# A change to a kernel

A Trainium2 kernel in raw Bass. Each change is traced through the code before it is run; then its result is given, and at the end why.

## The inputs

From the reference program:

~~~python
D_MODEL = 1024
BATCH = 1
SEQ = 512
DEPTH = 2
GRID_W = 64
N_MEM = 256
EPS = 1e-6
POOL_WIDTH = D_MODEL // 2
POOL_GROUPS = 4
POOL_GROUP_W = POOL_WIDTH // POOL_GROUPS
POOL_WINDOWS = (2, 4, 8, 16)
MLA_HEADS = 8
MLA_NOPE = 64
MLA_ROPE = 32
MLA_V = 64
MLA_QK = MLA_NOPE + MLA_ROPE
Q_LORA = D_MODEL // 4
KV_LORA = D_MODEL // 8
ROPE_THETA = 10000.0
Q_BLOCK = 128
W_IN_EVEN = POOL_WIDTH + Q_LORA + KV_LORA + MLA_ROPE
MIX_EVEN = POOL_WIDTH + MLA_HEADS * MLA_V
NA_HEADS = 16
NA_HEAD_DIM = 64
NA_KH = 8
NA_KW = 16
NA_WIDTH = NA_HEADS * NA_HEAD_DIM
MEM_HEADS = 4
MEM_HEAD_DIM = D_MODEL // MEM_HEADS
D_FF = 4 * D_MODEL
CTX_LEN = 256
N_RET_HEADS = 4
RET_HEAD_DIM = 128
N_GLA_HEADS = 4
GLA_KEY_DIM = 64
GLA_VAL_DIM = 128
GLA_GATE_RANK = 16
GLA_GATE_NORM = 16.0
D_FF_2 = 4 * D_MODEL
CHUNK = 64
ROPE_BASE = 10000.0
LN2 = 0.6931471805599453
RET_W = N_RET_HEADS * RET_HEAD_DIM
GLA_K = N_GLA_HEADS * GLA_KEY_DIM
GLA_V = N_GLA_HEADS * GLA_VAL_DIM
MIX_W = RET_W + GLA_V
def setup_inputs(seed=0):
    out = dict(first_inputs(seed))
    for name, value in second_inputs(seed + 1).items():
        if name != "x":
            out[name + "_2"] = value
    return out
def setup_inputs(seed=0):
    import zlib
    import numpy as np
    out = dict(_drawn_inputs(seed))
    spreads = {}
    factors = {'mix_norm_g': 4.163,
     'xattn_norm_g': 8.0,
     'mem_q_g': 8.0,
     'mem_tok_norm_g': 8.0,
     'mem_k_g': 8.0,
     'pool_scale': 4.696,
     'q_lora_g': 8.0,
     'kv_lora_g': 8.0,
     'mla_q_g': 8.0,
     'mla_k_g': 8.0,
     'na_q_g': 8.0,
     'na_k_g': 8.0,
     'na_rpb': 7.082,
     'ctx_2': 2.776,
     'norm1_g_2': 8.0,
     'gla_gate_b_2': 8.0,
     'gla_norm_g_2': 28.604,
     'norm2_g_2': 8.0,
     'final_g_2': 7.203}
    for name, (base, spread) in spreads.items():
        noise = np.random.default_rng([zlib.crc32(name.encode()), seed]).standard_normal(out[name].shape)
        drawn = base * np.exp(spread * noise) if base else spread * noise
        out[name] = jnp.asarray(drawn.astype(out[name].dtype))
    for name, factor in factors.items():
        out[name] = (out[name] * factor).astype(out[name].dtype)
    return out
~~~

## The kernel

This version passes the check below. Parts that the changes do not touch are left out, as marked.

~~~python
from contextlib import ExitStack
import concourse.bass as bass
import numpy as np
from concourse import mybir
F = mybir.dt.float32
R = mybir.dt.float32r
ALU = mybir.AluOpType
ACT = mybir.ActivationFunctionType
AX = mybir.AxisListType.X
EPS = 1e-6
S, C, D = 512, 256, 1024
NEG = -1.0e30
XR = 1408
XOFF = 640
VECS = [("mix_g0", 8), ("mix_g1", 8), ("xat_g0", 8), ("xat_g1", 8), ("ff_g0", 8), ("ff_g1", 8),
        ("mq_g0", 2), ("mq_g1", 2), ("mt_g", 8), ("mk_g", 2), ("pool_s", 4), ("ql_g", 2), ("kvl_g", 1),
        ("mlaq_g", 1), ("mlak_g", 1), ("naq_g", 1), ("nak_g", 1), ("n1_g0", 8), ("n1_g1", 8),
        ("n2_g0", 8), ("n2_g1", 8), ("gla_g0", 1), ("gla_g1", 1), ("fin_g", 8), ("decay", 16),
        ("ada_b0", 48), ("ada_b1", 48), ("cvec", 16)]
VOFF, VN = {}, 0
for _n, _w in VECS:
    VOFF[_n] = VN
    VN += _w
CSTS = [("ident", 128), ("ones", 128), ("blk64", 128), ("perm2d", 128), ("perm96", 128),
        ("LE", 128), ("GE", 128), ("GT", 128), ("LT", 128), ("namask", 64)]
COFF, CN = {}, 0
# ... lines 27 to 29 left out
class Engine:
    def __init__(self, sem):
        self.sem, self.n, self.queue, self.seen = sem, 0, [], {}
    def wait(self, *tokens):
        for t in tokens:
            if t is None:
                continue
            if isinstance(t, list):
                self.wait(*t)
                continue
            sem, value = t
            if self.seen.get(id(sem), 0) < value:
                self.seen[id(sem)] = value
                self.queue.append((None, sem, value))
    def __call__(self, fn, *tokens, inc=True):
        self.wait(*tokens)
        self.queue.append((fn, self.sem if inc else None, 1))
        if inc:
            self.n += 1
            return (self.sem, self.n)
        return None
    def last(self):
        return (self.sem, self.n)
    def emit(self, eng):
        for fn, sem, value in self.queue:
            if fn is None:
                eng.wait_ge(sem, value)
            else:
                ins = fn(eng)
                if sem is not None:
                    ins.then_inc(sem, value)
class Loader(Engine):
    def __init__(self):
        super().__init__(None)
        self.count = {}
    def load(self, sem, dst, src, *tokens):
        self.wait(*tokens)
        self.queue.append((lambda e, d=dst, s=src: e.dma_start(d, s), sem, 16))
        self.count[id(sem)] = self.count.get(id(sem), 0) + 16
        return (sem, self.count[id(sem)])
class Ring:
    def __init__(self, bufs):
        self.bufs, self.free, self.i = bufs, [[] for _ in bufs], -1
    def next(self):
        self.i = (self.i + 1) % len(self.bufs)
        return self.i, self.bufs[self.i], self.free[self.i]
def rows(ap):
    return ap.rearrange("(k p) n -> p k n", p=128)
MARKS = []
NPE = [0]
def program(nc, A, out):
    def mark(n):
        MARKS.append((n, sum(1 for q in pe.queue if q[0] is not None)))
    ctx = ExitStack()
    def sem(name):
        return ctx.enter_context(nc.semaphore(name))
    s_pe, s_act, s_dve = sem("s_pe"), sem("s_act"), sem("s_dve")
# ... lines 87 to 96 left out
    def place(shape, dt=F, offset=None):
        names[0] += 1
        n = int(np.prod(shape[1:])) * 4
        if offset is None:
            offset, at[0] = at[0], at[0] + (n + 31) // 32 * 32
        assert offset + n <= end, (shape, offset, n, end)
        return nc.alloc_sbuf_tensor_at(f"t{names[0]}", shape, dt, offset=offset)
    class Area:
        def __init__(self, base):
            self.at = base
        def __call__(self, shape, dt=F):
            t = place(shape, dt, self.at)
            self.at += (int(np.prod(shape[1:])) * 4 + 31) // 32 * 32
            return t
    X = place([128, 8, S])
    Y = place([128, 4096])
    CX = Y[:, 0:2048].rearrange("p (k t) -> p k t", k=8)
    memK = Y[:, 0:2048].rearrange("p (k t) -> p k t", k=8)
    memV = Y[:, 2048:4096].rearrange("p (i n) -> p i n", i=2)
    STG = [place([128, 2048]) for _ in range(2)]
    HL = [place([128, 2, 2048], R) for _ in range(2)]
    CST = place([128, CN])
    VEC = place([128, VN])
    MOD = [place([128, 48, 2]) for _ in range(2)]
    GM = place([128, 4, 8])
    SC = place([128, 16, 2])
    SIL = place([128, 8, 2])
    LG = place([128, 48])
    SQ = Ring([place([128, S]) for _ in range(2)])
    RS = Ring([place([128, S]) for _ in range(2)])
    TMP = Ring([place([128, S]) for _ in range(2)])
    ST4 = Ring([place([128, 4]) for _ in range(8)])
    DYN = at[0]
    HRoff = DYN
    HR = place([128, 2, 8, S + C], R, DYN)
# ... lines 132 to 134 left out
    P = [ctx.enter_context(nc.psum_tensor(f"ps{i}", [128, 512], F)) for i in range(8)]
    bf = [[] for _ in range(8)]
    def cst(name, rows_=128, cols=None):
        o = COFF[name]
        w = dict(CSTS)[name] if cols is None else cols
        return CST[0:rows_, o:o + w]
    def vec(name, i=0, n=1, rows_=128):
        o = VOFF[name] + i
        return VEC[0:rows_, o:o + n]
    cur = {"HR": HR}
    def barrier(*engines):
        every = [e.last() for e in (pe, act, dve) if e.n]
        for e in engines or (pe, act, dve, sp, pl):
            e.wait(*every)
    misc = {}
    groups = [0]
    def load(dst, src, *tokens, s=None, new=False):
        if new:
            groups[0] += 1
            misc["group"] = sem(f"s_load{groups[0]}")
        return sp.load(misc["group"] if s is None else s, dst, src, *tokens)
    plan = []
    def p_cols(name, w, c0s):
        for c0 in c0s:
            plan.append((rows(w)[:, :, c0:c0 + 256], 8, 256))
    def p_ff(w1, w2):
        def one(lst):
            for b in lst:
                plan.append(b)
        def f1(j):
            one([(rows(w1)[:, :, 512 * j + 256 * b:512 * j + 256 * b + 256], 8, 256) for b in range(2)])
        def f2(j):
            one([(rows(w2)[:, 4 * j:4 * j + 4, 512 * b:512 * b + 512], 4, 512) for b in range(2)])
# ... lines 168 to 190 left out
        def __init__(self):
            self.dmas, self.convs, self.takes = 0, 0, 0
            self.held = None
            self.landed, self.freed, self.ready = {}, {}, {}
            self.done = {}
# ... lines 196 to 223 left out
        def take(self):
            i = self.takes
            self.takes += 1
            c = i
            self.pump(c + 1)
            _, kc, n = plan[i]
            hl = HL[c % 2]
            self.cur = c
            return [hl[:, a, :].rearrange("p (k n) -> p k n", k=kc) for a in range(2)], self.ready[i]
        def give(self, token):
            self.done[self.cur] = token
    W = Stream()
    def mm(o, l, r, start, stop, *tokens, inc=False):
        return pe(lambda e: e.matmul(o, l, r, start=start, stop=stop, skip_group_check=True), *tokens, inc=inc)
    def tr(o, i, *tokens, inc=False, n=128):
        return pe(lambda e: e.transpose(o, i, cst("ident", n, n)), *tokens, inc=inc)
    def a_fn(o, i, f, *tokens, **kw):
        return act(lambda e: e.activation(o, i, f, **kw), *tokens)
    def exp_ln_tables():
        act.queue.append((lambda e: e.preload_act_table_set("natural_log_exp_and_others"), None, 0))
    def d_tt(o, a, b, op, *tokens):
        return dve(lambda e: e.tensor_tensor(o, a, b, op), *tokens)
    def d_ts(o, a, s1, s2, op0, op1, *tokens):
        return dve(lambda e: e.tensor_scalar(o, a, s1, s2, op0, op1), *tokens) if op1 is not None else \
            dve(lambda e: e.tensor_scalar(o, a, s1, None, op0), *tokens)
    def d_stt(o, a, s1, b, op0, op1, *tokens):
        return dve(lambda e: e.scalar_tensor_tensor(out=o, in0=a, scalar=s1, in1=b, op0=op0, op1=op1), *tokens)
    def d_cp(o, a, *tokens):
        return dve(lambda e: e.tensor_copy(o, a), *tokens)
    def split(hi, lo, src, *tokens):
        t = a_fn(hi, src, ACT.Copy, *tokens)
        u = d_tt(lo, src, hi.bitcast(F), ALU.subtract, t, *tokens)
        return [t, u]
    def rstds_begin(items, inv_n, rows_):
        res = []
        for ss, t in items:
            i, buf, free = RS.next()
            res.append([ss, i, buf[0:rows_, 0:ss.shape[-1]], t, free])
        for x in res:
            x[3] = d_ts(x[0], x[0], inv_n, EPS, ALU.mult, ALU.add, x[3])
        for x in res:
            x[3] = a_fn(x[2], x[0], ACT.Ln, x[3], x[4])
        for x in res:
            x[3] = a_fn(x[2], x[2], ACT.Exp, x[3], scale=-0.5)
        return res
    def rstds_end(res):
        for x in res:
            x[3] = d_stt(x[0], x[2], -0.5, x[0], ALU.mult, ALU.mult, x[3])
            x[3] = d_tt(x[0], x[0], x[2], ALU.mult, x[3])
            x[3] = d_stt(x[2], x[0], 1.5, x[2], ALU.add, ALU.mult, x[3])
        return [(i, o, t, t) for (_, i, o, t, _) in res]
    def rstds(items, inv_n, rows_):
        return rstds_end(rstds_begin(items, inv_n, rows_))
    def rstd(ss, n, inv_n, rows_, tss):
        return rstds([(ss, tss)], inv_n, rows_)[0]
    def sumsq(srcs, ones_, bank, off, n, rows_, tokens):
        o = P[bank][0:rows_, off:off + n]
        for j, s_ in enumerate(srcs):
            i, sq, free = SQ.next()
            t = a_fn(sq[0:rows_, 0:n], s_, ACT.Square, free, tokens)
            last = j == len(srcs) - 1
            t = mm(o, ones_, sq[0:rows_, 0:n], j == 0, last, t, bf[bank] if j == 0 else None, inc=True)
            SQ.free[i] = [t]
        return o, t
# ... lines 288 to 317 left out
                def rest(v=v, hi=hi, lo=lo, u=u, j=j, k=k, sh=None if shift is None else shift(k)):
                    if sh is None:
                        w = d_tt(lo, v, hi.bitcast(F), ALU.subtract, u)
                    else:
                        w = d_stt(lo, v, sh, hi.bitcast(F), ALU.add, ALU.subtract, u)
                    TMP.free[j] = [u, w]
                    th[k] += [u, w]
# ... lines 325 to 330 left out
    def gather(seg, src, n, tok):
        ring = (SQ, TMP)[seg]
        i, b, free = ring.next()
        t = a_fn(b[:, 0:n], src, ACT.Square, tok, free)
        ring.free[i] = [t]
        pending.append((seg, b[:, 0:n], n, ring, i, t))
    def flush_gathered():
        for (seg, v, n, ring, i, t) in pending:
            k, _ = gathered.get(seg, (0, None))
            t = mm(P[6 + seg][:, 0:n], cst("ones"), v, k == 0, k == 7, t, bf[6 + seg] if k == 0 else None, inc=True)
            ring.free[i] = [t]
            gathered[seg] = (k + 1, t)
        pending.clear()
    def taken(seg):
        flush_gathered()
        k, t = gathered.pop(seg)
        assert k == 8
        return 6 + seg, P[6 + seg][:, 0:(S, C)[seg]], t
    side = []
    def tick():
        while side:
            try:
                next(side[0])
                return
            except StopIteration:
                side.pop(0)
    def finish_side(g=None):
        while side and (g is None or g in side):
            tick()
    def later(g):
        side.append(g)
        return g
# ... lines 363 to 451 left out
    def cp(o, i, *tokens, scale=None, who=None):
        tog[0] ^= 1
        if tog[0] if who is None else who:
            if scale is not None:
                return a_fn(o, i, ACT.Copy, *tokens, scale=scale)
            return a_fn(o, i, ACT.Copy, *tokens)
        if scale is not None:
            return d_ts(o, i, scale, None, ALU.mult, None, *tokens)
        return d_cp(o, i, *tokens)
    class Modulation:
        def __init__(self, l, bufs, accs):
            self.l, self.bufs, self.at, self.landed, self.freed = l, bufs, 0, {}, {}
            self.accs = accs
            self.load(0)
            self.load(1)
        def load(self, b):
            if b < 24:
                dst = self.bufs[b % 2][:, :].rearrange("p (k n) -> p k n", k=8)
                self.landed[b] = pl.load(s_ada[b % 2], dst, rows(A["ada_w_2"][self.l])[:, :, 256 * b:256 * b + 256],
                                         self.freed.get(b - 2))
# ... lines 472 to 502 left out
    def feed_forward(segs, th, upd, ada=None):
        T = S + C if ada is None else S
        ar = Area(DYN + 2 * 8 * T * 4)
        HID = Ring([ar([128, 2, 4, T], R) for _ in range(2)])
# ... lines 507 to 509 left out
        def raws():
            if mod is not None:
                mod.step()
# ... lines 513 to 515 left out
            def evac(m, views, t):
                rd = []
                for (pv, t0, n) in views:
                    x, tb, fr = TMP.next()
                    v = tb[:, 0:n]
                    u = a_fn(v, pv, ACT.Relu, t, fr)
                    rd.append(u)
                    u = a_fn(v, v, ACT.Square, u)
                    w = split(hid[:, 0, m, t0:t0 + n], hid[:, 1, m, t0:t0 + n], v, u, free)
                    TMP.free[x] = w
                    done[m] += w
                return rd
# ... lines 528 to 531 left out
        def f2(j):
            i, hid, done = slots[j]
            for b in range(2):
                lin_block(hid, list(range(4)), segs, upd(j == 7), 512, done, m0=4 * b)
                HID.free[i] = [pe.last()]
                raws()
# ... lines 538 to 580 left out
                def divide(s_=s_, st=st, k=k, t=t, nrm=nrm):
                    t = dve(lambda e, a=st[:, 3:4], b=st[:, 2:3]: e.reciprocal(a, b), t)
                    t = d_ts(s_, s_, st[:, 3:4], None, ALU.mult, None, t)
                    ST4.free[k] = [t]
                    nrm.append(t)
# ... lines 586 to 640 left out
    def head_norm(srcs, n, ones_, inv_n, rows_, gains, dsts, tok, res, bank=6):
# ... lines 642 to 655 left out
    def rotate(x, n, perm, rows_, cos, sin, tok, bank=7):
        o = P[bank][0:rows_, 0:n]
        t = mm(o, perm, x, True, True, tok, bf[bank], inc=True)
        j, tb, fr = TMP.next()
        v = tb[0:rows_, 0:n]
        t1 = d_tt(v, o, sin, ALU.mult, t, fr, tok)
        bf[bank] = [t1]
        t2 = d_tt(x, x, cos, ALU.mult, t)
        t3 = d_tt(x, x, v, ALU.add, t1, t2)
        TMP.free[j] = [t3]
        return t3
    def add_x(segs_dst, scale=None):
        def update(last):
            def evac(m, views, t):
                rd = []
                for si, (pv, t0, n) in enumerate(views):
                    dst = segs_dst[si][:, m, :]
                    if scale is None:
                        u = d_tt(dst, pv, dst, ALU.add, t, xt[0])
                    else:
                        u = d_stt(dst, pv, scale(m, si), dst, ALU.mult, ALU.add, t, xt[0])
                    if last:
                        gather(si, dst, n, u)
                    rd.append(u)
                return rd
# ... lines 681 to 684 left out
    both = [(0, S), (S, C)]
    t_c = load(CST[:, :], A["cst"], new=True)
    ar = Area(D1)
    XIN = [ar([128, D]) for _ in range(4)]
    MIN = [ar([128, D]) for _ in range(2)]
    MT = ar([128, 8, C])
# ... lines 691 to 697 left out
    def transpose_in(tiles, dst):
        n = 128 * len(tiles)
        ts = []
        for k in range(8):
            bk = k % 4
            for i, tl in enumerate(tiles):
                t = tr(P[bk][:, 128 * i:128 * i + 128], tl[:, 128 * k:128 * k + 128],
                       bf[bk] if i == 0 else None, inc=i == len(tiles) - 1)
            u = cp(dst[:, k, :], P[bk][:, 0:n], t)
            bf[bk] = [u]
            ts.append(u)
        return ts
# ... lines 710 to 713 left out
    misc["sil"] = a_fn(SIL[:, :, :], vec("cvec", 0, 16).rearrange("p (k c) -> p k c", c=2), ACT.Silu)
    exp_ln_tables()
    dc = vec("decay", 0, 16)
    t = a_fn(LG[:, 0:16], dc, ACT.Exp)
    t1 = d_ts(LG[:, 16:32], LG[:, 0:16], -1.0, 1.0, ALU.mult, ALU.add, t)
    t2 = a_fn(LG[:, 32:48], LG[:, 16:32], ACT.Ln, t1)
    t = d_stt(LG[:, 0:16], LG[:, 16:32], -1.0, LG[:, 0:16], ALU.add, ALU.add, t1)
    t = dve(lambda e: e.reciprocal(LG[:, 16:32], LG[:, 16:32]), t, t2)
    t = d_tt(LG[:, 0:16], LG[:, 0:16], LG[:, 16:32], ALU.mult, t)
    t = d_tt(LG[:, 0:16], LG[:, 32:48], LG[:, 0:16], ALU.subtract, t, t2)
    for l in range(2):
        t = d_ts(LG[:, 8 * l + 4:8 * l + 8], LG[:, 8 * l + 4:8 * l + 8], -1.0, None, ALU.mult, None, t)
    misc["lg"] = t
    def transposes_of_x():
        pe.wait(t_x2)
        xt[0] = []
        for k in range(8):
            bk = 6 + k % 2
            for i in range(4):
                t = tr(P[bk][:, 128 * i:128 * i + 128], XIN[i][:, 128 * k:128 * k + 128],
                       bf[bk] if i == 0 else None, inc=i == 3)
            u = cp(X[:, k, :], P[bk][:, :], t)
            bf[bk] = [u]
            xt[0].append(u)
            if k % 2:
                yield
    later(transposes_of_x())
    ZB = place([128, 128], F, D1 + 60000)
    tz = dve(lambda e: e.memset(ZB[0:1, :], 0.0))
    n_rpb = 16 * 64 * 465
    t = load(A["bounce"][0:128].rearrange("(a n) -> a n", a=1), ZB[0:1, :], tz, s=s_bounce)
    t = load(A["bounce"][128 + n_rpb:256 + n_rpb].rearrange("(a n) -> a n", a=1), ZB[0:1, :], tz, s=s_bounce)
    for h in range(0, 16, 4):
        t = load(A["bounce"][128 + 29760 * h:128 + 29760 * (h + 4)].rearrange("(h c n) -> h c n", h=4, c=64),
                 bass.AP(A["na_rpb"].tensor, 465 * h, [[465, 4], [0, 64], [1, 465]]), s=s_bounce)
    misc["bounce"] = t
    mark('memkv')
    memt, memn = [], []
    def squares_of_x():
        for k in range(0, 8, 2):
            sq = []
            for kk in (k, k + 1):
                i, b, free = SQ.next()
                sq.append((i, b, a_fn(b[:, :], X[:, kk, :], ACT.Square, free, xt[0])))
            yield
            for j, (i, b, t) in enumerate(sq):
                t = mm(P[7][:, :], cst("ones"), b[:, :], k + j == 0, k + j == 7, t, bf[7] if k + j == 0 else None,
                       inc=True)
                SQ.free[i] = [t]
        misc["x"] = (7, P[7][:, :], t)
    gx = later(squares_of_x())
    def ev_k(m, views, t):
        u = d_cp(memK[:, m, :], views[0][0], t)
        memt.append(u)
        if m % 2:
            v = [memK[:, m - 1 + j, :] for j in range(2)]
            later(head_norm(v, C, cst("ones"), 1.0 / 256, 128, [vec("mk_g", 0), vec("mk_g", 1)], v, memt[m - 1:m + 1],
                            memn, bank=6))
        return [u]
    for b in range(4):
        lin_block(HR, list(range(8)), [(S, C)], ev_k, 256, th, m0=2 * b)
    def ev_v(i, pv, t, cb):
        u = cp(memV[:, i - 4, 256 * cb:256 * cb + 256], pv, t, who=cb % 2)
        memt.append(u)
        return u
    for b in range(4):
        lin_tok([4, 5], ev_v, th, b)
    finish_side(gx)
    def pool_and_mla():
        barrier(act, dve, sp)
        HR = cur["HR"]
        th = norm_to_hr([(X, S, 0, lambda k: vec("mix_g0", k), None, misc["x"])], xt[0])
        ar = Area(D1S)
        M = ar([128, 2, 8, S], R)
        CQ = ar([128, 2, S])
        CKV = ar([128, S])
        KR = ar([128, S])
        U = ar([128, S + 32])
        U2 = ar([128, S + 32])
        INV = ar([128, 4, S])
        PW = ar([128, 4, 128])
        WQ = ar([128, 2, 768])
        WKV = ar([128, 1024])
        PB = ar([128, 2, S])
        tw = load(INV[:, :, :], A["poolinv"], new=True)
        tw = load(PW[:, :, :], A["pool_w"][0].rearrange("g c d -> c g d"))
        tw = load(WQ[:, :, :], rows(A["w_uq"][0]))
        tw = load(WKV[:, :], A["w_ukv"][0])
        z = dve(lambda e: e.memset(U[:, :], 0.0))
        z = dve(lambda e: e.memset(U2[:, :], 0.0))
        busy = [z]
        got, mt, gens = {}, {}, {}
        tq, tkv = [], []
        def mix(m, tb, t1):
            yield
            o = P[6 + m % 2][:, :]
            t2 = mm(o, PW[:, m, :], tb, True, True, t1, tw, bf[6 + m % 2], inc=True)
            t3 = a_fn(M[:, 0, m, :], o, ACT.Copy, t2, scale=vec("pool_s", m))
            t3 = d_stt(M[:, 1, m, :], o, vec("pool_s", m), M[:, 0, m, :].bitcast(F), ALU.mult, ALU.subtract, t3)
            bf[6 + m % 2] = [t3]
            mt[m] = [t3]
        def ev(m, views, t):
            pv = views[0][0]
            if m < 4:
                cp_ = d_cp(U[:, 16:16 + S], pv, t, busy[0])
                a, b = U, U2
                lo, hi = 8, 8 + S + 15
                t1 = d_tt(b[:, lo:hi], a[:, lo - 1:hi - 1], a[:, lo:hi], ALU.add, cp_)
                a, b = b, a
                step = 1
                for _ in range(m):
                    lo, hi = lo + step, hi - step
                    if step == 4:
                        lo, hi = 16, 16 + S
                    t1 = d_tt(b[:, lo:hi], a[:, lo - step:hi - step], a[:, lo + step:hi + step], ALU.add, t1)
                    a, b = b, a
                    step *= 2
                t1 = d_tt(b[:, 16:16 + S], a[:, 16:16 + S], INV[:, m, :], ALU.mult, t1, tw)
                if m > 1:
                    finish_side(gens[m - 2])
                tb = PB[:, m % 2, :]
                t1 = d_tt(tb, b[:, 16:16 + S], pv, ALU.subtract, t1, mt.get(m - 2))
                z1 = dve(lambda e: e.memset(U[:, :], 0.0), t1)
                busy[0] = dve(lambda e: e.memset(U2[:, :], 0.0), z1)
                gens[m] = mix(m, tb, t1)
                if m < 2:
                    later(gens[m])
                return [t1]
            if m < 6:
                got[m] = d_cp(CQ[:, m - 4, :], pv, t)
                if m == 5:
                    v = [CQ[:, 0, :], CQ[:, 1, :]]
                    later(head_norm(v, S, cst("ones"), 1.0 / 256, 128, [vec("ql_g", 0), vec("ql_g", 1)], v,
                                    [got[4], got[5]], tq, bank=6))
            elif m == 6:
                got[m] = d_cp(CKV[:, :], pv, t)
                later(head_norm([CKV[:, :]], S, cst("ones"), 1.0 / 128, 128, [vec("kvl_g", 0)], [CKV[:, :]],
                                [got[6]], tkv, bank=7))
            else:
                got[m] = a_fn(KR[64:96, :], pv[96:128, :], ACT.Copy, t)
            return [got[m]]
        lin_block(HR, list(range(8)), lat, ev, 256, th, tiles=[(96, 6), (128, 7)])
        for b in (2, 0, 1):
            lin_block(HR, list(range(8)), lat, ev, 256, th, m0=2 * b)
        barrier(act, dve, sp)
        a2, a3 = Area(HRoff), Area(D1S + 2 * 16384 + 8192)
        CS = a2([96, S])
        SN = a2([96, S])
        SB = Ring([a2([128, 4, S]) for _ in range(2)])
        V = a3([128, 4, 512])
        QK = Ring([a2([96, 2, S]), a3([96, 2, S])])
        PT = Ring([a2([128, 4, S]), ar([128, 4, S])])
        WKVh = WKV[:, :].rearrange("p (h n) -> p h n", n=128)
        tr_ = load(CS[:, :], A["cos96"], new=True)
        tr_ = load(SN[:, :], A["sin96"])
        tv = []
        qk, preps = {}, {}
        def prep(h):
            i, b, free = QK.next()
            x = [b[:, 0, :], b[:, 1, :]]
            ones_ = cst("ones", 96, 96)
            for kk in range(2):
                t = mm(P[6][0:96, :], WQ[:, kk, 96 * h:96 * h + 96], CQ[:, kk, :], kk == 0, kk == 1,
                       bf[6] if kk == 0 else None, tq, inc=kk == 1)
            u0 = a_fn(x[0], P[6][0:96, :], ACT.Copy, t, free)
            bf[6] = [u0]
            t = mm(P[7][0:64, :], WKVh[:, h, 0:64], CKV[:, :], True, True, bf[7], tkv, inc=True)
            u1 = a_fn(x[1][64:96, :], KR[64:96, :], ACT.Copy, free)
            u1 = a_fn(x[1][0:64, :], P[7][0:64, :], ACT.Copy, t, free)
            bf[7] = [u1]
            yield
            sq = []
            for a, u in ((0, u0), (1, u1)):
                j, sb_, fr = SQ.next()
                sq.append((j, sb_[0:96, :], a_fn(sb_[0:96, :], x[a], ACT.Square, fr, u)))
            yield
            sums = []
            for a in range(2):
                j, v, t = sq[a]
                t = mm(P[6 + a][0:96, :], ones_, v, True, True, t, bf[6 + a], inc=True)
                SQ.free[j] = [t]
                sums.append((P[6 + a][0:96, :], t))
            res = []
            begun = rstds_begin(sums, 1.0 / 96, 96)
            bf[6] = bf[7] = [pe.last()]
            yield
            for a, (j, r, t1, t3) in enumerate(rstds_end(begun)):
                bf[6 + a] = [t1]
                res.append([d_stt(x[a], x[a], vec(("mlaq_g", "mlak_g")[a], 0, 1, 96), r, ALU.mult, ALU.mult, t3)])
                RS.free[j] = res[a]
            yield
            done = [rotate(x[a], S, cst("perm96", 96, 96), 96, CS[:, :], SN[:, :], res[a] + [tr_], bank=6 + a)
                    for a in range(2)]
            qk[h] = (i, x[0], x[1], done)
        def value(i):
            t = mm(P[i][:, :].rearrange("p (h n) -> p h n", n=64), CKV[:, 128 * i:128 * i + 128], WKVh[:, :, 64:128],
                   True, True, bf[i], tkv, inc=True)
            u = cp(V[:, i, :], P[i][:, :], t)
            bf[i] = [u]
            tv.append(u)
        finish_side()
        g0, g1, g2, g3 = prep(0), prep(1), gens[2], gens[3]
        for g in (g2, g3):
            next(g)
        next(g0)
        next(g0)
        next(g1)
        value(0)
        value(1)
        next(g0)
        value(2)
        value(3)
        next(g0)
        next(g1)
        next(g0, None)
        next(g1)
        next(g1)
        next(g2, None)
        next(g3, None)
        next(g1, None)
        preps[0] = preps[1] = None
        def scores(h, qt):
            i, q, k, t = qk[h]
            return [(q[:, 128 * qt:128 * qt + 128], k[:, :])]
        def release(h, t):
            QK.free[qk[h][0]] = [t]
            if h + 2 < 8:
                preps[h + 2] = later(prep(h + 2))
        def ready(h):
            if preps[h] is not None:
                finish_side(preps[h])
            return tv + qk[h][3]
        t2 = softmax_attention(8, 512, SB, PT, scores, 96 ** -0.5, None,
                               lambda h, kt, m: V[:, kt, 64 * h:64 * h + 64], 1, ready,
                               lambda h, m: (64 * (h % 2), 64 * (h % 2) + 64, M, 4 + h // 2), release,
                               (0, 1))
        return M, [mt[k] if k < 4 else t2[k] for k in range(8)]
    class AreaPair:
        def __init__(self, a, top, b):
            self.a, self.top, self.b = a, top, b
        def __call__(self, shape, dt=F):
            n = int(np.prod(shape[1:])) * 4
            return self.a(shape, dt) if self.a.at + n <= self.top else self.b(shape, dt)
    def neighbourhood():
        barrier()
        HR = cur["HR"]
        th = norm_to_hr([(X, S, 0, lambda k: vec("mix_g1", k), None, taken(0))], xt[0])
        ar = Area(D1S)
        M = place([128, 2, 8, S], R, ar.at)
        Q = ar([128, 8, S])
        K = ar([128, 8, S])
        V = ar([128, 4, D])
        gens, nt = {}, [[] for _ in range(8)]
        def ev(m, views, t):
            dst = (Q if m < 8 else K)[:, m % 8, :]
            u = cp(dst, views[0][0], t)
            gens[m] = later(head_norm([dst], S, cst("blk64"), 1.0 / 64, 128, [vec("naq_g" if m < 8 else "nak_g")],
                                      [dst], [u], nt[m % 8], bank=6 + m % 2))
            return [u]
        for b in range(8):
            lin_block(HR, list(range(8)), lat, ev, 256, th, m0=2 * b)
        def evv(i, pv, t, cb):
            return cp(V[:, i, 256 * cb:256 * cb + 256], pv, t, who=i // 2 % 2)
        for b in range(4):
            lin_tok(list(range(4)), evv, th, b)
        finish_side()
        barrier(act, dve, sp)
        a2 = AreaPair(Area(HRoff), HRoff + 32768, ar)
        SB = Ring([a2([128, 4, S]) for _ in range(2)])
        PT = Ring([a2([128, 4, S]) for _ in range(2)])
        BT = Ring([a2([128, 16, 64]) for _ in range(2)])
        t_b = [misc["bounce"]]
        bt = {}
        def bias_load(h):
            i, b, free = BT.next()
            g = A["bounce"]
            for half in range(2):
                base = 128 + 64 * 465 * h + 15 - 31 * half
                src = bass.AP(g.tensor, base, [[464, 64], [31, 16], [1, 64]])
                t = load(b[64 * half:64 * half + 64, :, :], src, free, t_b, s=s_bias[i])
            bt[h] = (i, b, t)
        def bias_mask(h):
            i, b, t = bt[h]
            m = cst("namask").rearrange("p (a k) -> p a k", a=1).broadcast_to([128, 16, 64])
            bt[h] = (i, b, d_tt(b[:, :, :], b[:, :, :], m, ALU.add, t))
        bias_load(0)
        bias_mask(0)
        def bias(h, qt):
            i, b, u = bt[h]
            if qt == 0 and h < 15:
                bias_load(h + 1)
            if qt == 3 and h < 15:
                bias_mask(h + 1)
            BT.free[i] = [(s_dve, dve.n + 1)]
            return b[:, 7 - 2 * qt:15 - 2 * qt, :], u
        def hp(h):
            return 64 * (h % 2), 64 * (h % 2) + 64
        def scores(h, qt):
            a, b = hp(h)
            return [(Q[a:b, h // 2, 128 * qt:128 * qt + 128], K[a:b, h // 2, :])]
        t2 = softmax_attention(16, 512, SB, PT, scores, 0.125, bias,
                               lambda h, kt, m: V[:, kt, 64 * h:64 * h + 64], 1, lambda h: nt[h // 2],
                               lambda h, m: (*hp(h), M, h // 2))
        return M, t2
    def mem_attention(l):
        barrier()
        HR = cur["HR"]
        th = norm_to_hr([(X, S, 0, lambda k: vec(f"xat_g{l}", k), None, taken(0))], xt[0])
        ar = Area(D1S)
        Q = ar([128, 8, S])
        SB = Ring([ar([128, 4, 256]) for _ in range(2)])
        PT = Ring([ar([128, 2, S]) for _ in range(2)])
        tqs = []
        def ev(m, views, t):
            u = cp(Q[:, m, :], views[0][0], t)
            tqs.append(u)
            if m % 2:
                h = m // 2
                v = [Q[:, 2 * h + j, :] for j in range(2)]
                gens[h] = later(head_norm(v, S, cst("ones"), 1.0 / 256, 128,
                                          [vec(f"mq_g{l}", 0), vec(f"mq_g{l}", 1)], v, tqs[2 * h:2 * h + 2],
                                          tn[h], bank=6 + h % 2))
            return [u]
        tn, gens = [[] for _ in range(4)], {}
        for b in range(4):
            lin_block(HR, list(range(8)), lat, ev, 256, th, m0=2 * b)
        def ready(h):
            finish_side(gens[h])
            return [tn[h], memt, memn]
        t2 = softmax_attention(4, 256, SB, PT,
                               lambda h, qt: [(Q[:, 2 * h + j, 128 * qt:128 * qt + 128], memK[:, 2 * h + j, :])
                                              for j in range(2)],
                               1.0 / 16, None, lambda h, kt, m: memV[:, kt, 256 * h + 128 * m:256 * h + 128 * m + 128],
                               2, ready, lambda h, m: (0, 128, HR, 2 * h + m))
        return HR, t2
    def project_out(xr, segs, th, upd):
        for b in range(4):
            lin_block(xr, list(range(8)), segs, upd(True), 256, th, m0=2 * b)
        xt[0] = [dve.last()]
    def out_split(dst, k, r0, r1, src, tok):
        t = a_fn(dst[r0:r1, 0, k, 0:S], src, ACT.Copy, tok)
        return [t, d_tt(dst[r0:r1, 1, k, 0:S], src, dst[r0:r1, 0, k, 0:S].bitcast(F), ALU.subtract, t)]
    for e in (dve, pe, act):
        e.wait(t)
    cur["HR"] = place([128, 2, 8, S], R, DYN)
    for l in range(2):
        mark(f'mix{l}')
        xr, th = pool_and_mla() if l == 0 else neighbourhood()
        mark('out')
        project_out(xr, lat, th, add_x([X]))
        mark('mem')
        xr, th = mem_attention(l)
        mark('memout')
        project_out(xr, lat, th, add_x([X]))
        mark('ff')
        barrier()
        th = norm_to_hr([(X, S, 0, lambda k: vec(f"ff_g{l}", k), None, taken(0))], xt[0])
        feed_forward(lat, th, add_x([X]), ada=l)
        xt[0] = [dve.last()]
    mark('ctxin')
    barrier()
    cur["HR"] = HR
    ar = Area(D1)
    CIN = [ar([128, D]) for _ in range(2)]
    for i in range(2):
        t_x = load(CIN[i][:, :], A["ctx_2"][0, 128 * i:128 * i + 128, :], new=i == 0)
    pe.wait(t_x)
    transpose_in(CIN, CX)
    barrier()
    def modulation(l, which, norm):
        o = 24 * which
        for c in range(2):
            t = d_stt(GM[:, c, :], MOD[l][:, o + 8:o + 16, c], 1.0, vec(norm, 0, 8), ALU.add, ALU.mult)
        return t
    def norm_mod(l, which, norm, ctx_too):
        t = modulation(l, which, norm)
        o = 24 * which
        streams = [(X, S, 0, lambda k: GM[:, 0, k:k + 1], lambda k: MOD[l][:, o + k, 0:1], taken(0))]
        if ctx_too:
            streams.append((CX, C, S, lambda k: GM[:, 1, k:k + 1], lambda k: MOD[l][:, o + k, 1:2],
                            taken(1) if 1 in gathered or any(p[0] == 1 for p in pending) else None))
        return norm_to_hr(streams, [t, xt[0]])
    def hybrid(l, need_ctx):
        T = S + C
        mark('B2proj_ret')
        barrier()
        th = norm_mod(l, 0, f"n1_g{l}", True)
        ar = Area(D1)
        MR = ar([128, 4, T])
        Q = ar([128, 4, T])
        K = ar([128, 4, T])
        V = ar([128, 6, 512])
        CT = ar([128, XR])
        DR = ar([128, XR])
        segs_q = both if need_ctx else lat
        t_r = load(CT[:, 0:S], A["cos2d"], new=True)
        t_r = load(CT[:, S:2 * S], A["sin2d"])
        t_d = load(DR[:, :], A["drel"], new=True)
        def turned(x, t, bank):
            yield
            rotate(x, S, cst("perm2d"), 128, CT[:, 0:S], CT[:, S:2 * S], [t, t_r], bank=bank)
        def ev_qk(m, views, t):
            rd = []
            for (pv, t0, n) in views:
                if m < 4:
                    u = a_fn(Q[:, m, t0:t0 + n], pv, ACT.Copy, t, scale=128 ** -0.5)
                    x = Q[:, m, 0:S]
                else:
                    u = d_cp(K[:, m - 4, t0:t0 + n], pv, t)
                    x = K[:, m - 4, 0:S]
                if t0 == 0:
                    later(turned(x, u, 6 + m % 2))
                rd.append(u)
            return rd
        def ev_gate(dst, off):
            def ev(m, views, t):
                return [a_fn(dst[:, m - off, t0:t0 + n], pv, ACT.Silu, t) for (pv, t0, n) in views]
            return ev
        def ev_v(dst, scale=None):
            def ev(i, pv, t, cb):
                return cp(dst[:, i, 256 * cb:256 * cb + 256], pv, t, who=i // 2 % 2)
            return ev
# ... lines 1136 to 1177 left out
        def weights(h):
            lf, lb = LG[:, 8 * l + h:8 * l + h + 1], LG[:, 8 * l + 4 + h:8 * l + 5 + h]
            tct[h] = []
            for c0, c1 in ((640, 1152), (256, 640), (1152, 1408), (0, 256)):
                v, r = CT[:, c0:c1], DR[:, c0:c1]
                t = d_ts(v, r, lb, None, ALU.mult, None, dve.last())
                t = d_stt(v, r, lf, v, ALU.mult, ALU.min, t)
                tct[h].append((c0, c1, a_fn(v, v, ACT.Exp, t)))
        def part(h, c0, n):
            return [t for (a, b, t) in tct[h] if a < c0 + n and c0 < b]
# ... lines 1188 to 1204 left out
        def key_values(h, i, q0, n, first, last, j, a, t):
            ob = 2 + 2 * (h % 2) + (q0 > 0)
            t = mm(P[ob][:, 0:n], V[:, i, 128 * h:128 * h + 128], a[:, 0:n], first, last, t,
                   bf[ob] if first else None, inc=True)
            SQ.free[j] = [t]
            return t
# ... lines 1211 to 1232 left out
        MG = ar([128, 4, T])
        GQ = ar([128, 2, T])
        GK = ar([128, 2, T])
        KT = ar([128, 6, 256])
        GV = ar([128, 6, 512])
        DT = ar([33, T])
        UP = ar([33, 512])
        rest = ar.at
        t_up = load(UP[:, :], A[f"up{l}"], new=True)
        def ev_gqk(m, views, t):
            rd = []
            for (pv, t0, n) in views:
                if m < 2:
                    rd.append(a_fn(GQ[:, m, t0:t0 + n], pv, ACT.Copy, t, scale=0.125))
                else:
                    rd.append(d_cp(GK[:, m - 2, t0:t0 + n], pv, t))
            return rd
        def ev_d(m, views, t):
            return [a_fn(DT[0:32, t0:t0 + n], pv[96:128, :], ACT.Copy, t) for (pv, t0, n) in views]
        lin_block(HR, list(range(8)), segs_q, ev_gqk, 256, th, m0=0)
        lin_block(HR, list(range(8)), both, ev_gqk, 256, th, m0=2, keep=True)
# ... lines 1254 to 1259 left out
        lin_block(HR, list(range(8)), both, ev_d, 256, th, tiles=[(128, 0)])
# ... lines 1261 to 1266 left out
        G = a2([128, 6, 256])
        QD = a2([128, 2, T])
        KI = a2([128, 2, T])
        KE = a2([128, 6, 256])
        STT = a2([128, 2, 12, 128])
        O = a2([128, 4, T])
        DEC = a2([128, 2, 12])
# ... lines 1274 to 1363 left out
            def inside(i, par):
                b0, bk = 64 * par, par
                for x in range(2):
                    t = mm(P[bk][:, 128 * x:128 * x + 128], KI[b0:b0 + 64, x, 128 * i:128 * i + 128],
                           QD[b0:b0 + 64, x, 128 * i:128 * i + 128], True, True, bf[bk] if x == 0 else None,
                           tki[x], tqd[x], inc=True)
                j, a, fr = SQ.next()
                t = d_ts(a[:, 0:256], P[bk][:, 0:256], 3.0e38, -3.0e38, ALU.min, ALU.max, t, fr)
                bf[bk] = [t]
                mk = cst(msk).rearrange("p (a k) -> p a k", a=1).broadcast_to([128, 2, 128])
                av = a[:, 0:256].rearrange("p (a k) -> p a k", a=2)
                return j, a, dve(lambda e, av=av, mk=mk: e.tensor_tensor(av, av, mk, ALU.mult), t)
# ... lines 1376 to 1443 left out
                def rest(h=h, t0=t0, n=n, v=v, u=u):
                    th[4 + h] += [u, d_tt(HR[:, 1, 4 + h, t0:t0 + n], v, HR[:, 0, 4 + h, t0:t0 + n].bitcast(F),
                                          ALU.subtract, u)]
# ... lines 1447 to 1461 left out
    XN = ar([128, 8, S])
    OT = [ar([128, D]) for _ in range(4)]
# ... lines 1464 to 1481 left out
        def _(e):
            sp.emit(e)
        @block.tensor
        def _(e):
            pe.emit(e)
        @block.scalar
        def _(e):
            act.emit(e)
        @block.vector
        def _(e):
            dve.emit(e)
        @block.gpsimd
        def _(e):
            pl.emit(e)
# ... lines 1496 to 1545 left out
NAMES = ["x", "mem", "w_mem_q", "w_mem_o", "w_ff1", "w_ff2", "w_mem_kv", "w_in_e", "pool_w", "w_uq", "w_ukv",
# ... lines 1547 to 1549 left out
    def pk(v):
        return v.reshape(-1, 128).T
    def pad(v):
        o = np.zeros((128, 1), v.dtype)
        o[:len(v), 0] = v
        return o
# ... lines 1556 to 1579 left out
def build(nc, arrays):
    A = {n: nc.dram_tensor(f"in_{n}", x.shape, F, kind="ExternalInput").ap() for n, x in arrays.items()}
    A["bounce"] = nc.dram_tensor("bounce", (16 * 64 * 465 + 256,), F).ap()
    out = nc.dram_tensor("out_0", (1, S, D), F, kind="ExternalOutput").ap()
    program(nc, A, out)
def kernel(**inputs):
    import concourse.bacc as bacc
    from concourse.bass_utils import run_bass_kernel_spmd
    arrays = lay_out(inputs)
    nc = bacc.Bacc("TRN2", target_bir_lowering=False, num_devices=1)
    build(nc, arrays)
    r = run_bass_kernel_spmd(nc, [{f"in_{n}": x for n, x in arrays.items()}], core_ids=[0])
    return r.results[0]["out_0"]
~~~

## The check

Each version is built for the chip and then run in the instruction-level simulator with its race detector on. The run must end, and the outputs must be finite and agree with the reference within bounds. A version can fail by a data race, a semaphore race, a deadlock, NaN or inf, wrong values, a read of memory that it has not written, or a refusal by the build. The simulator fills memory that was never written with NaN and refuses most reads of bytes that still belong to an earlier tile.

## Change 1, to the kernel above

~~~diff
--- before.py
+++ after.py
@@ -911,6 +911,8 @@
             u = cp(V[:, i, :], P[i][:, :], t)
             bf[i] = [u]
             tv.append(u)
+        for i in range(4):
+            value(i)
         finish_side()
         g0, g1, g2, g3 = prep(0), prep(1), gens[2], gens[3]
         for g in (g2, g3):
@@ -918,18 +920,14 @@
         next(g0)
         next(g0)
         next(g1)
-        value(0)
-        value(1)
         next(g0)
-        value(2)
-        value(3)
+        next(g2, None)
+        next(g3, None)
         next(g0)
         next(g1)
         next(g0, None)
         next(g1)
         next(g1)
-        next(g2, None)
-        next(g3, None)
         next(g1, None)
         preps[0] = preps[1] = None
         def scores(h, qt):
~~~

### Trace

1. Hunks in order.
   - Hunk 1 adds `for i in range(4): value(i)` before `finish_side()`. It touches PSUM banks 0-3, V, CKV, WKV, `bf[0..3]`, `tkv` and `tv`.
   - Hunk 2 removes the four single `value` calls. It also moves `next(g2, None)` and `next(g3, None)` from near the end to just after the third `next(g0)`. Those touch banks 6 and 7, `bf[6]`, `bf[7]`, M and PB.

2. Is `tkv` filled when `value(0)` is traced ahead of `finish_side()`? `mm` reads the list at call time, so an empty list would drop the wait. The CKV `head_norm` is queued at m=6, before mix(0). `tick` always advances `side[0]`. At m=2 the evacuation calls `finish_side(gens[0])`, which cannot retire mix(0) until everything ahead of it is done. The blocks run in order 2, 0, 1, so m=2 has passed by then. The body of `head_norm` is left out, but its result list `tkv` is handed over at that call. The wait is therefore present.

3. Does PE know that WKV has landed? `value` carries no `tw`. mix(0) ran on PE with `tw`, the fourth load on that group semaphore, value 64, and all four loads share it. PE is in the wait already, so this order holds.

4. Is V's space free? M takes 32768 bytes, and CQ, CKV and KR take 4096+2048+2048 = 8192, so `a3` starts at U. V's 8192 bytes cover U, U2 (2176 each) and 3840 bytes of INV. Their users are DVE work before `barrier(act, dve, sp)`, and the `cp` into V runs on ACT or DVE after it. For banks 0-3, `bf[i]` comes from `lin_block` (partly left out). Nothing printed between the old and new places touches those banks: `prep` and `mix` use only 6 and 7. Hunk 1 is clean.

5. Now the generators, with the new order written out: g2 and g3 to their first `yield`; g0, g0, g1, g0, g2, g3, g0, g1, and so on.
   - g0 first: Q into P[6], K into P[7]; `bf[6] = [u0]`, `bf[7] = [u1]`.
   - g0 second: squares.
   - g1 first: the same two banks, waiting on u0 and u1, leaving its own copies in `bf`.
   - g0 third: `mm(P[6 + a][0:96, :], ones_, v, ...)` puts the sums of squares into P[6] and P[7]. Then `rstds_begin` runs, and `bf[6] = bf[7] = [pe.last()]`.

6. What protects those sums after the third step? `rstds_begin` holds the PSUM views themselves: `d_ts(x[0], x[0], inv_n, EPS, ...)` rewrites P[6] and P[7] in place on DVE, and Ln on ACT reads them. `rstds_end`, in g0's fourth step, reads and rewrites x[0] again. Meanwhile `bf` names only a PE token, the sum matmul itself. That token covers no DVE or ACT access.

7. In the old order, the calls between the third and fourth g0 steps were `value(2)` and `value(3)`, on banks 2 and 3, so the weak token met no writer of 6 or 7.

8. In the new order g2 comes there. mix(2) has o = P[6][:, :] and issues `mm(o, PW[:, m, :], tb, True, True, t1, tw, bf[6 + m % 2], inc=True)`. Its waits are t1 (a DVE token from the pooling of m=2, long past), `tw` (already seen) and PE's own count. None covers the new `d_ts` or the Ln. PE can write all of P[6] as soon as the sums are done, while DVE is at its in-place step. mix(3) does the same to P[7].

9. Could some other wait on PE close it? PE's latest outside waits are the two Square tokens from ACT, issued before `rstds_begin`. None follows. The Trainium skill's PSUM page also says two engines on one bank and quadrant at once are an error that the hardware does not arbitrate.

10. Even on a lucky schedule, `rstds_end` reads `x[0]` after mix(2) has replaced the sums with pool output. Its d_stt depends only on the Exp token, so the norm of head 0 would be wrong as well. The later moves (g0 fourth, g1) only inherit this.

11. Weighing: the hoisted `value` calls hold. The moved mix steps write banks 6 and 7 with no order against DVE and ACT accesses of the pending sums. This holds on every schedule and a race detector meets it before any output is compared; wrong values would be the consequence. The forecast is a data race in PSUM.

Verdict before the run: it fails with a data race (chance of passing: 3 in 100).

### Result

The version failed with a data race.

~~~text
PsumBankConflict: PSUM bank conflict (core 0): PE WRITE(ps6) and the earlier DVE WRITE(ps6) both use PSUM bank 6, partitions 0-31, and nothing orders them: the earlier instruction is DVE instruction #169 and engine PE is only synchronized with DVE instructions through #166.
Prior Instruction I-23434 : DVE TensorScalarPtr wait:S[s_pe]>=78 out=[dt.float32@ps6_set:[[512, 96], [1, 512]]] in=[dt.float32@ps6_set:[[512, 96], [1, 512]], 0.010416666666666666, 0.000001] op0=AluOpType.mult reverse0=False op1=AluOpType.add reverse1=False apply_transpose=False is_tensor_scalar_addr=False is_scalar_tensor_tensor=False is_tensor_tensor_scan=False negate_second_output=False  update:S[s_dve]++1
Current Instruction I-1756 :  PE Matmult wait:S[s_pe]>=79 out=[dt.float32@ps6_set:[[512, 128], [1, 512]]] in=[dt.float32@t49_97_set:[[1024, 128], [1, 512]], dt.float32@t46_94_set+256:[[512, 128], [1, 128]]] start_tensor_calc=True stop_tensor_calc=True tile_size=(128, 128) tile_position=(0, 0)  update:S[s_pe]++1
~~~

## Trying a fix

Steps 6 to 8 found this: DVE #169 is the in-place `d_ts` on `ps6`, the `Matmult` is mix(2)'s, and PE knows DVE only through #166. The mix steps need the DVE tokens that `rstds_end` leaves in `bf`, so they belong after g0's fourth step.

~~~diff
--- before.py
+++ after.py
@@ -922,7 +922,7 @@
         next(g1)
         next(g0)
+        next(g0)
         next(g2, None)
         next(g3, None)
-        next(g0)
         next(g1)
         next(g0, None)
~~~

After g0's fourth step `bf[6]` and `bf[7]` hold the last DVE tokens of the norms, which follow the Ln reads and every use of the sums. Both mix matmuls wait on them, and g0's rotations then wait on the mix evacuations. The next g1 step uses no bank. No space or ring changes, and queue order follows trace order, so no deadlock cycle arises. The remaining risk is a left-out line about banks 0-3 or `tkv`. Chance of passing: 95 in 100.

The patched version passed the check.

The pass confirms that the race is gone with the hoisted `value` calls kept; each moved line was not tested alone, and the patched version was not run on a chip. It cures the fault and gives up only mix's place ahead of g0's fourth step. "The mix steps need the DVE tokens" is too strong: before the third `next(g0)`, `bf` holds g1's copies, which by the printed code also suffice. The forecast rested in part on left-out lines about banks 0-3 and `tkv`.

## Why change 1 failed

The deciding rule, on the Trainium skill's PSUM page, is that two engines may not use one bank and quadrant with no order between them. The chip does not arbitrate, so it would be harmed too. Before the change, only `value(2)` and `value(3)`, on banks 2 and 3, stood between the third and fourth `next(g0)`, so the PE-only token met no writer of the sums.

The trace in hindsight. The forecast was right, by the right cause; steps 6 and 8 decided it.

Step 9 is false in "PE's latest outside waits are the two Square tokens from ACT": head 0's squares are queued before g1's first step, and the sum matmuls also wait for `bf[6]` and `bf[7]`, then g1's later ACT copies. Those copies still precede `rstds_begin`, so the conclusion holds.

Step 4's "Their users are DVE work" omits the DMA load that fills INV.

Step 10's second fault follows from DVE queue order but was not run; the patched version lacks it, since both mixes follow `rstds_end`. Its pass also supports the hoisted `value` calls under the checker. Steps 2 and 4 leaned on the left-out `head_norm` and `lin_block`.

To carry over. When a generator step that writes a PSUM bank is moved between two steps of another that uses the same bank, check whether its waits, the bank's free token among them, cover every DVE or ACT access still to come to a PSUM view that is held, or merely the PE write that made it.
